# A change to a kernel

A Trainium2 kernel in raw Bass. Each change is traced through the code before it is run; then its result is given, and at the end why.

## The inputs

From the reference program:

~~~python
D_MODEL = 1024
BATCH = 1
SEQ = 256
DEPTH = 1
CHUNK = 64
N_META = 16
BLOCK = math.gcd(N_META, CHUNK)
N_MIXERS = 2
N_LAYERS_A = (DEPTH + N_MIXERS - 1) // N_MIXERS
N_LAYERS_B = DEPTH // N_MIXERS
EPS = 1e-6
D_FF = 2816
A_HEADS = 8
A_DK = D_MODEL // 2 // A_HEADS
A_DV = D_MODEL // A_HEADS
A_CONV = 4
A_QK = A_HEADS * A_DK
A_V = A_HEADS * A_DV
A_COLS = 2 * A_QK + 2 * A_V + 2 * A_HEADS
B_HEADS = 8
B_DK = 128
B_DV = D_MODEL // B_HEADS
B_F = B_HEADS * B_DK
B_I = B_HEADS * B_DV
B_COLS = 2 * B_F + 2 * B_I
DEPTH_2 = 2
HEAD_DIM = 64
N_ATT_HEADS = 8
ATT_WIDTH = N_ATT_HEADS * HEAD_DIM
N_CONV_GROUPS = 8
CONV_WIDTH = 512
MIX_WIDTH = ATT_WIDTH + CONV_WIDTH
IN_COLS = 4 * ATT_WIDTH + 4 * CONV_WIDTH
CONV_K = 3
DILATED_CONFIGS = ((128, 1), (512, 4), (2048, 16))
NUM_BUCKETS = 32
MAX_DISTANCE = 1024
Q_BLOCK = 128
_drawn_inputs = setup_inputs
def setup_inputs(seed=0):
    out = dict(first_inputs(seed))
    for name, value in second_inputs(seed + 1).items():
        if name != "x":
            out[name + "_2"] = value
    return out
def setup_inputs(seed=0):
    import zlib
    import numpy as np
    out = dict(_drawn_inputs(seed))
    spreads = {}
    factors = {'a_conv_b': 3.932, 'rel_bias_2': 3.425, 'post_norm_g_2': 4.11}
    for name, (base, spread) in spreads.items():
        noise = np.random.default_rng([zlib.crc32(name.encode()), seed]).standard_normal(out[name].shape)
        drawn = base * np.exp(spread * noise) if base else spread * noise
        out[name] = __import__('jax').numpy.asarray(drawn.astype(out[name].dtype))
    for name, factor in factors.items():
        out[name] = (out[name] * factor).astype(out[name].dtype)
    return out
~~~

## The kernel

This version passes the check below. Parts that the changes do not touch are left out, as marked.

~~~python
from contextlib import ExitStack
import numpy as np
import concourse.bass as bass
from concourse import mybir
F32 = mybir.dt.float32
F32R = mybir.dt.float32r
ALU = mybir.AluOpType
ACT = mybir.ActivationFunctionType
AX_X = mybir.AxisListType.X
P = 128
D = 1024
KT = D // P
S = 256
NMETA = 16
T = S + NMETA
DFF = 2816
NF = DFF // P
# ... lines 18 to 36 left out
C_ID = 0
# ... lines 38 to 58 left out
    mult = (np.abs(rel) <= 64).astype(np.float64) + (rel % 4 == 0) + (rel % 16 == 0)
# ... lines 60 to 65 left out
        self.handle, self.count, self.at = handle, 0, {}
def tick(signal, event):
    signal.count += 1
    signal.at[event] = signal.count
    return signal.handle, 1
# ... lines 71 to 76 left out
def build(nc, xT, wst, wada, vec, cst, tab, rb, outT):
    ctx = ExitStack()
    with ctx:
        def sb(name, shape, dt=F32, c=ctx):
            return c.enter_context(nc.sbuf_tensor(name, shape, dt))
# ... lines 82 to 86 left out
        u1 = sb("u1", [P, KT, T], F32R)
        u2 = sb("u2", [P, KT, T], F32R)
# ... lines 89 to 97 left out
        rst2 = sb("rst2", [P, 4])
# ... lines 99 to 103 left out
        mod = sb("mod", [P, 48])
        part = sb("part", [P, 96])
        G2 = sb("G2", [P, 2, KT])
# ... lines 107 to 114 left out
        ps = ctx.enter_context(nc.psum_tensor("ps", [P, 8, 512], F32))
        drt = nc.dram_tensor("bias_rows", [NH, 512], F32)
        h1, h2, acc, adr, hf, si = [], [], [], [], [], []
        ax = None
        for n in (T, S):
# ... lines 120 to 127 left out
            if ax is None:
# ... lines 129 to 140 left out
                rows = sb("rows", [8, 4, S], F32, ax)
# ... lines 142 to 149 left out
        for l in range(2):
            lx = ExitStack()
            qk.append(sb(f"qk{l}", [P, 8, S], F32, lx))
            Vt.append(sb(f"Vt{l}", [P, 2, 512], F32, lx))
            sg.append(sb(f"sg{l}", [P, 4, S], F32, lx))
            Sb.append(sb(f"Sb{l}", [P, 4, 2, S], F32, lx))
            PT.append(sb(f"PT{l}", [P, 2, 2, S], F32, lx))
            st_.append(sb(f"st{l}", [P, 4, 6], F32, lx))
            at_.append(sb(f"at{l}", [P, 2, S], F32, lx))
            cu.append(sb(f"cu{l}", [P, S + 2], F32, lx))
            cw_.append(sb(f"cw{l}", [P, 5, S], F32, lx))
            m1.append(sb(f"m1{l}", [P, 8, S], F32R, lx))
# ... lines 162 to 167 stand in the diff
                last_side = sb("last_side", [P, 2, CH], F32R, lx)
                lx.close()
        ident = cs[:, C_ID:C_ID + 128]
        ones = cs[:, C_ONE:C_ONE + 128]
        mk = cs[:, C_MASK:C_MASK + 272]
        r0 = tmp[:, 2, :]
# ... lines 174 to 182 left out
        ygf, hTf, vrow, tmf = flat(yg), flat(hT), flat(pair), flat(tmp)
        grow = flat(sq)[:, 0:D]
        C_F, C_A = (0, 99), 66
        C_QK, C_G, C_V = (165, 209), (177, 217), ((173, 174, 175, 176), (202, 204, 206, 208))
# ... lines 187 to 214 left out
        def signal(name):
            signals.append(Signal(ctx.enter_context(nc.semaphore(name))))
            return signals[-1]
        s_raw = [signal(f"raw_landed{i}") for i in range(NRAW)]
        s_adr = [signal(f"adr_landed{i}") for i in range(NADR)]
        s_x = [signal(f"x_landed{i}") for i in range(4)]
        s_vec, s_cst, s_msk, s_fold = signal("vec_landed"), signal("cst_landed"), signal("msk_landed"), signal("fold_landed")
        s_tab, s_rb, s_brow, s_btile = signal("tab_landed"), signal("rb_landed"), signal("bias_stored"), signal("bias_landed")
        s_out = signal("out_stored")
        s_proj, s_colsum, s_spread, s_ada = signal("proj_done"), signal("colsum_done"), signal("spread_done"), signal("ada_summed")
# ... lines 225 to 230 stand in the diff
        s_zp, s_qkA, s_gact, s_sw, s_exp, s_osq = signal("zp_copied"), signal("qk_made"), signal("log_gate"), signal("sw_exp"), signal("exp_made"), signal("out_squared")
        s_hsq, s_vrow0 = signal("h_squared"), signal("first_v_rows")
        s_split, s_u2, s_h2, s_y2 = signal("w2_made"), signal("u2_made"), signal("h2_made"), signal("y2_made")
        s_dz, s_wts, s_cact, s_gh, s_first, s_acc, s_part, s_mod = signal("dz_made"), signal("wts_made"), signal("cact_made"), signal("gh_made"), signal("x_squares"), signal("ada_added"), signal("ada_folded"), signal("mod_made")
        s_hy, s_stat, s_scaled, s_hd, s_tmp, s_G = signal("hy_made"), signal("norm_step"), signal("y_scaled"), signal("h_added_dve"), signal("tmp_made"), signal("gains_made")
        s_zero, s_cv, s_gate, s_acol, s_swm, s_swd, s_den, s_og = signal("zp_zeroed"), signal("conv_tap"), signal("gate_step"), signal("acol_made"), signal("sw_masked"), signal("sw_weighted"), signal("den_step"), signal("og_times_y")
        s_sb, s_max, s_rec, s_cu, s_tap, s_fin = signal("sb_made"), signal("max_made"), signal("rec_made"), signal("cu_zeroed"), signal("tap_made"), signal("out_made")
        s_vrow1 = signal("second_v_rows")
        s_eps, s_one, s_xacc, s_pow, s_bias, s_accy, s_accg = signal("eps_set"), signal("ones_set"), signal("x_sq_added"), signal("pow_made"), signal("bias_row"), signal("sq_added"), signal("sqg_added")
        s_hp, s_pad, s_nrm, s_m2, s_cp = signal("h_added_pool"), signal("pads_set"), signal("p_normalised"), signal("m2_made"), signal("conv_gated")
        counting = [True]
        bank = {}
        last_of = {}
        def at(s, event):
            return s.at.get(event, 1) if counting[0] else s.at[event]
        def read(key):
            b, k = bank[key]
            return s_bank[b].handle, k
        def reading(key):
            return s_bank[bank[key][0]].handle, 1
        def bank_of(key):
            return bank[key][0]
        def tensor(e):
            rot, spare, uses = [0], [], [0] * 8
            def place(key, b=None):
                if b is None:
                    b = spare.pop() if spare else rot[0] % 4
                    rot[0] += b < 4
                if uses[b]:
                    e.wait_ge(s_bank[b].handle, uses[b])
                uses[b] += 1
                bank[key] = (b, uses[b])
                return b
# ... lines 264 to 269 left out
            def block(key, c, x1, x2, n, mid=None, where=KT - 2):
# ... lines 271 to 276 left out
                m.then_inc(*tick(s_proj, key))
                last_of[c] = key
            def dense(count):
                for _ in range(count):
                    e.matmul(ps[:, 4, 0:256], dz[:, 0:128], dz[:, :], start=True, stop=True)
# ... lines 282 to 284 left out
            def head(keys, c, x1, x2, n, high, low, order=range(KT), fill=6, hook=None):
                e.wait_ge(s_split.handle, c + len(keys))
                b_ = [place(key) for key in keys]
                dense(fill)
                for i, kt in enumerate(order):
                    if hook:
                        hook(i)
                    o = kt * P
                    last = i == KT - 1
                    e.wait_ge(*high(kt))
                    if last:
                        e.wait_ge(*low(kt))
                        for j, b in enumerate(b_):
                            m = products(ps[:, b, 0:n], c + j, kt, x1[:, kt, :], x2[:, kt, :], False, True)
                            m.then_inc(*tick(s_proj, keys[j]))
                            last_of[c + j] = keys[j]
                        break
                    for j, b in enumerate(b_):
                        e.matmul(ps[:, b, 0:n], PLACE[c + j][0][:, o:o + P], x1[:, kt, :], start=i == 0, stop=False)
                        e.matmul(ps[:, b, 0:n], PLACE[c + j][1][:, o:o + P], x1[:, kt, :], start=False, stop=False)
                    e.wait_ge(*low(kt))
                    for j, b in enumerate(b_):
                        e.matmul(ps[:, b, 0:n], PLACE[c + j][0][:, o:o + P], x2[:, kt, :], start=False, stop=False)
                if len(keys) == 4:
                    spare.append(7)
# ... lines 310 to 321 left out
            def u_of(s):
                return (lambda k: (s_u1.handle, at(s_u1, (s, k)))), (lambda k: (s_u2.handle, at(s_u2, (s, k))))
# ... lines 324 to 329 left out
            def first_stage():
                x1, x2 = u1[:, :, :], u2[:, :, :]
# ... lines 332 to 371 left out
            def ffn_out(f, s, n):
                t, c = 0, C_F[f] + 2 * NF - 1
                for j in range(KT):
                    key = ("out", s, j)
                    b = place(key)
                    for kt in range(NF):
# ... lines 378 to 388 left out
                        if kt == NF - 1:
                            m.then_inc(*tick(s_proj, key))
                            last_of[c] = key
                        elif t % 8 == 7:
                            m.then_inc(*tick(s_proj, ("chunk", c)))
# ... lines 394 to 405 left out
            def mixer_out(s, c, x1, x2, high, low, order, hook=None):
                keys = [("out", s, j) for j in range(KT)]
# ... lines 408 to 425 left out
                column_sums(5, hyg[:, 1, :], S, W_TWO, SUM_C, False, True).then_inc(*tick(s_colsum, ("sumc", s)))
            def both_scales(s, n, rows_of_gains=False):
                if rows_of_gains:
                    gain_rows(0, 0)
                    dense(1)
                e.wait_ge(s_pow.handle, at(s_pow, ("r1", s)))
# ... lines 432 to 442 stand in the diff
                for j in range(4):
                    k = 4 * half + j
                    m = e.transpose(ps[:, b, 128 * j:128 * j + 128], GP2[:, l, k:k + 1].broadcast_to([P, P]), ident)
                m.then_inc(*tick(s_grow, (l, half)))
            def rows_of_h(t):
                for k in range(KT):
                    if k % 4 == 0:
                        b = place(("hrow", t, k // 4), 4 + 2 * t + k // 4)
# ... lines 451 to 454 left out
            def rows_to_features(t, hf):
                e.wait_ge(*((s_vrow1.handle, at(s_vrow1, t)) if hf else (s_vrow0.handle, at(s_vrow0, t))))
                b = place(("ut", t, hf), bank_of(("tok", 0, t, hf)))
                for j in range(4):
                    o = 512 * hf + 128 * j
                    m = e.transpose(ps[:, b, 128 * j:128 * j + 128], vrow[:, o:o + 128], ident)
                m.then_inc(*tick(s_utr, (t, hf)))
            def mlstm():
                x1, x2 = u1[:, :, :], u2[:, :, :]
                c = C_A
                def v_transpose(h):
                    e.wait_ge(*read(("v", h)))
# ... lines 467 to 489 left out
                def sums_over_keys(h):
                    e.wait_ge(*read(("score", h)))
                    if h == NH - 1:
                        e.wait_ge(*read(("vt", h)))
# ... lines 494 to 499 left out
                def output(h):
                    e.wait_ge(*read(("num", h)))
# ... lines 502 to 505 left out
                keys = [("gates",)] + [(x, j) for j in range(8) for x in ("qk", "v")]
# ... lines 507 to 537 left out
            def second_stage():
                x1, x2 = u1[:, :, 0:S], u2[:, :, 0:S]
# ... lines 540 to 546 left out
                keys = [("in", 1, i) for i in range(2 * NF)]
# ... lines 548 to 550 left out
            def attention(l):
                x1, x2 = u1[:, :, 0:S], u2[:, :, 0:S]
                def scores(k):
                    e.wait_ge(*read(("qk", l, 4 + k)))
# ... lines 555 to 561 left out
                def transposes(h):
                    e.wait_ge(s_nrm.handle, at(s_nrm, (l, h, 1)))
                    b = place(("pt", l, h), 5)
                    for j in range(2):
                        for t in range(2):
                            m = e.transpose(ps[:, b, S * j + 128 * t:S * j + 128 * t + 128],
                                            Sb[l][:, h % 4, t, 128 * j:128 * j + 128], ident)
                    m.then_inc(*tick(s_ptr, (l, h)))
                def values(k):
                    e.wait_ge(*read(("pt", l, 2 * k + 1)))
                    b = place(("o", l, k), 6)
                    for j in range(2):
                        for i in range(2):
                            h, hp = 2 * k + i, 64 * i
                            m = e.matmul(ps[hp:hp + 64, b, 0:S], Vt[l][:, j, 64 * h:64 * h + 64], PT[l][:, i, j, :],
                                         start=j == 0, stop=j == 1, skip_group_check=True)
                    m.then_inc(*tick(s_val, (l, k)))
                def value_step(b, kt, t):
                    c = C_V[l][kt // 2]
                    e.wait_ge(s_split.handle, c + 1)
                    a, bw = (w[:, 512 * (kt % 2):512 * (kt % 2) + 512] for w in PLACE[c])
# ... lines 583 to 595 stand in the diff
                    for kt in range(KT):
                        for t in range(2):
                            m = value_step(b_[t], kt, t)
                        if kt % 2:
                            m.then_inc(*tick(s_proj, ("V", 0, kt // 2)))
                            last_of[C_V[0][kt // 2]] = ("V", 0, kt // 2)
                else:
                    for t in range(2):
                        b = place(("V", 1, t), 5 + t)
                        for kt in range(KT):
                            m = value_step(b, kt, t)
                        m.then_inc(*tick(s_proj, ("V", 1, t)))
                        if t == 0:
                            gain_rows(1, 0)
# ... lines 610 to 615 stand in the diff
                    k, p_ = i // 4, i % 4
                    if p_ in (0, 1) and 0 < k < 5:
                        transposes(2 * k - 2 + p_)
                    if p_ == 0 and k < 4:
                        scores(k)
                    if p_ == 3 and 0 < k:
                        values(k - 1)
# ... lines 623 to 629 stand in the diff
                    for hf in range(2):
                        a, b = (w[:, 512 * hf:512 * hf + 512] for w in PLACE[C_OUT[l][i]])
                        key = ("tok", l, t, hf)
                        out = ps[:, place(key) if i == 0 else bank_of(key), :]
# ... lines 634 to 639 stand in the diff
                for i in range(KT):
                    e.wait_ge(s_split.handle, C_OUT[l][i] + 1)
                    products_of(i, 0)
                    if i < early:
# ... lines 644 to 654 stand in the diff
            mlstm()
            second_stage()
            ffn_out(1, "f1", S)
            both_scales("f1", S, True)
            for l in range(2):
                attention(l)
                token_outputs(l)
        def scalar(e):
            made = [0]
            def split_to(c):
                while made[0] <= min(c, NCHUNK - 1):
# ... lines 666 to 668 left out
                    if k in BEFORE:
                        e.wait_ge(s_proj.handle, at(s_proj, last_of[BEFORE[k]]))
                    e.copy(PLACE[k][0], raw[:, k % NRAW, :]).then_inc(*tick(s_upper, k))
            def proj(key):
                e.wait_ge(s_proj.handle, at(s_proj, key))
            def out_of(key, n=S):
                return ps[:, bank_of(key), 0:n]
            def first_input():
                e.wait_ge(s_vec.handle, 16)
                e.activation(tmp[:, 0, 0:8], vc[:, V_C:V_C + 8], ACT.Tanh, scale=0.5).then_inc(*tick(s_tanh, "c"))
                split_to(0)
                for k in range(KT):
                    e.wait_ge(s_x[k // 2].handle, 16)
                    e.mul(u1[:, k, :], hT[:, k, :], norm_gain(0, k)).then_inc(*tick(s_u1, ("f0", k)))
                split_to(1)
                for k in range(KT):
# ... lines 685 to 694 left out
                    e.activation(dst, hT[:, k, :], ACT.Square).then_inc(*tick(s_sq, ("x", k)))
                split_to(6)
            def ffn_in(f, n):
                c0 = C_F[f]
                def upper(j):
                    e.wait_ge(*read(("in", f, 2 * j + 1)))
                    e.copy(h1[f][:, j, :], hf[f][:, j % 2, :]).then_inc(*tick(s_h1, (f, j)))
                for j in range(NF):
# ... lines 703 to 706 left out
                    e.wait_ge(*read(("in", f, 2 * j)))
# ... lines 708 to 711 left out
            def ffn_out(f, s, n):
                t, c = 0, C_F[f] + 2 * NF - 1
                for j in range(KT):
# ... lines 715 to 719 left out
                    if j == 0:
                        if f == 0:
                            e.wait_ge(s_gh.handle, at(s_gh, 1))
                        e.activation(sqa[:, 0, 0:n], src, ACT.Square).then_inc(*tick(s_sq, (s, 0)))
# ... lines 724 to 765 left out
            def mlstm():
# ... lines 767 to 796 left out
                e.activation(emc[:, :, :], ps[:, 6, 32:48].rearrange("p (t h) -> p t h", h=8), ACT.Exp,
                             scale=-1.0).then_inc(*reading(("gt",)))
# ... lines 799 to 840 left out
            def attention(l):
                def tanh_of(key, before):
# ... lines 843 to 845 left out
                    e.activation(cw_[l][:, 4, :], out_of(key), ACT.Tanh, scale=0.5).then_inc(*tick(s_tanh, key))
                def split_mix(k, src):
                    e.copy(m1[l][:, k, :], src).then_inc(*tick(s_m1, (l, k)))
                def value_copy(t):
                    e.copy(Vt[l][:, t, :], ps[:, 5 + t, :]).then_inc(*reading(("V", l, t)))
# ... lines 851 to 857 left out
                for j in range(8):
# ... lines 859 to 862 left out
                    e.copy(qk[l][:, j, :], ps[:, b, S - 1::-1] if j < 4 else ps[:, b, 0:S]).then_inc(*reading(("qk", l, j)))
# ... lines 864 to 868 left out
                def transposes(h):
# ... lines 870 to 872 left out
                    e.copy(PT[l][:, h % 2, :, :], ps[:, 5, :].rearrange("p (j q) -> p j q", q=S)).then_inc(
# ... lines 874 to 882 left out
                for i in range(21):
# ... lines 884 to 888 left out
                    if p_ == 3 and 0 < k:
                        e.wait_ge(*read(("o", l, k - 1)))
# ... lines 891 to 901 left out
                    elif p_ == 0:
                        proj(key)
                        if k > 1:
                            e.wait_ge(*read(("g", l, i - 3)))
                        e.copy(cw_[l][:, 0, :], out_of(key)).then_inc(*reading(key))
            def squares_of_rows(l, t, hf):
                y = (hTf if l else ygf)[:, 1024 * t + 512 * hf:1024 * t + 512 * hf + 512]
                proj(("tok", l, KT - 1, t, hf))
                e.activation(y, ps[:, bank_of(("tok", l, t, hf)), :], ACT.Square, scale=1.0 / 32,
                             accum_out=sums[:, 2 * t + hf:2 * t + hf + 1]).then_inc(*tick(s_osq, (l, t, hf)))
            def next_input():
                def rows(t):
# ... lines 914 to 936 stand in the diff
                gain_rows(1)
            def token_outputs():
                split_to(NCHUNK - 1)
                for t in range(2):
                    for hf in range(2):
                        squares_of_rows(1, t, hf)
            def shift_of(l):
                return lambda k: mod[:, 24 * l + k:24 * l + k + 1]
# ... lines 945 to 947 left out
            normalised("f0", T, None)
            mlstm()
            weighed()
            split_to(C_F[1] + NW - 1)
            e.wait_ge(s_spread.handle, at(s_spread, ("r1", "a")))
            ffn_in(1, S)
# ... lines 954 to 959 stand in the diff
            attention(1)
            token_outputs()
        def vector(e):
            made, added = [0], [0]
            def split_to(c):
                while made[0] <= min(c, NCHUNK - 1):
# ... lines 966 to 969 left out
                    e.tensor_tensor(b, raw[:, k % NRAW, :], a.bitcast(F32), ALU.subtract).then_inc(*tick(s_split, k))
            def proj(key):
                e.wait_ge(s_proj.handle, at(s_proj, key))
            def out_of(key, n=S):
                return ps[:, bank_of(key), 0:n]
            def ada_step(f):
# ... lines 976 to 982 left out
                else:
                    e.wait_ge(s_acc.handle, at(s_acc, k - 3))
                    e.scalar_tensor_tensor(a, w, x, a, ALU.mult, ALU.add).then_inc(*tick(s_acc, k))
            def ada_fold(f, third):
# ... lines 987 to 991 left out
                e.tensor_reduce(part[:, 32 * third:32 * third + 32], tr[:, a].rearrange("p (c f) -> p c f", f=32), AX_X,
                                ALU.add).then_inc(*tick(s_part, (f, third)))
            def modulation(l):
# ... lines 995 to 999 left out
                m.then_inc(*reading(("ada", l)))
            def gain_weight(col, g, n=1):
                return e.scalar_tensor_tensor(wts[:, col + 1:col + 2 * n:2], g, 1.0 / D, g, ALU.mult, ALU.mult)
            def layer_gains(l):
                e.wait_ge(*read(("ada", l)))
                e.scalar_tensor_tensor(G2[:, l, :], mod[:, 24 * l + 8:24 * l + 16], 1.0,
                                       vc[:, V_PRE + 8 * l:V_PRE + 8 * l + 8], ALU.add, ALU.mult).then_inc(*tick(s_G, ("G", l)))
                e.tensor_tensor(GP2[:, l, :], mod[:, 24 * l + 16:24 * l + 24], vc[:, V_POST + 8 * l:V_POST + 8 * l + 8],
                                ALU.mult).then_inc(*tick(s_G, ("GP", l)))
            def first_input():
                e.wait_ge(s_eps.handle, 1)
                e.tensor_copy(dz[:, :], eps3[:, 0:1].broadcast_to([P, 256])).then_inc(*tick(s_dz, 0))
                e.wait_ge(s_one.handle, at(s_one, "sst"))
                e.wait_ge(s_tanh.handle, at(s_tanh, "c"))
                e.scalar_tensor_tensor(tmp[:, 1, 0:8], tmp[:, 0, 0:8], 1.0, vc[:, V_C:V_C + 8], ALU.add, ALU.mult).then_inc(
# ... lines 1015 to 1020 left out
                e.memset(wts[:, :], 1.0 / D).then_inc(*tick(s_wts, "one"))
                e.wait_ge(s_wts.handle, at(s_wts, "one"))
                e.memset(wts[:, 1:2], 2.0 / D).then_inc(*tick(s_wts, "two"))
# ... lines 1024 to 1029 left out
                for k in range(KT):
                    e.wait_ge(s_u1.handle, at(s_u1, ("f0", k)))
                    e.scalar_tensor_tensor(u2[:, k, :], hT[:, k, :], norm_gain(0, k), u1[:, k, :].bitcast(F32), ALU.mult,
                                           ALU.subtract).then_inc(*tick(s_u2, ("f0", k)))
                split_to(2)
                for k in (6, 7):
# ... lines 1036 to 1038 left out
                    e.tensor_tensor(sq[:, k % 4, :], sq[:, (k - 1) % 4, :], sq[:, k % 4, :], ALU.add).then_inc(
# ... lines 1040 to 1043 left out
                e.tensor_scalar(sst[0:16, 2:3], ps[0:16, 7, 4:5], EPS, None, ALU.add).then_inc(*reading(("sum", "x")))
                e.wait_ge(*read(("sum", "x")))
# ... lines 1046 to 1049 left out
                e.tensor_copy(r0, ps[:, 6, 0:T]).then_inc(*reading(("r1", "x")))
            def ffn_in(f, n):
                c0 = C_F[f]
                def lower(j):
                    e.wait_ge(s_h1.handle, at(s_h1, (f, j)))
                    e.tensor_tensor(h2[f][:, j, :], hf[f][:, j % 2, :], h1[f][:, j, :].bitcast(F32), ALU.subtract).then_inc(
                        *tick(s_h2, (f, j)))
                for j in range(NF):
# ... lines 1058 to 1064 left out
                    if j == 0:
                        e.wait_ge(*read(("r1", "x") if f == 0 else ("r2", "a")))
                    e.tensor_tensor(zg[:, i, 0:n], out_of(kg, n), r0[:, 0:n], ALU.mult).then_inc(*reading(kg))
# ... lines 1068 to 1071 left out
                    e.tensor_tensor(hf[f][:, i, :], si[f][:, i, :], out_of(ku, n), ALU.mult).then_inc(*reading(ku))
# ... lines 1073 to 1075 left out
            def products_with_h(s, j, n):
# ... lines 1077 to 1082 left out
                e.wait_ge(*read(("out", s, j)))
# ... lines 1084 to 1088 left out
                e.tensor_tensor(sqa[:, 2, 0:n], sqa[:, 2, 0:n], hyg[:, j % 2, 0:n], ALU.add).then_inc(
                    *tick(s_hy, (s, "sum", j)))
            def ffn_out(f, s, n):
                for j in range(KT):
                    split_to(C_F[f] + 2 * NF + (NF * j + NF - 1) // 8 + NW - 1)
                    while j < 4 and 0 < added[0] % 24 < (17, 20, 22, 24)[j]:
                        ada_step(f)
                    if 3 <= j < 6:
# ... lines 1097 to 1102 stand in the diff
            def mixer_out(s, c):
                for j in range(KT):
                    if j > 2:
                        split_to(c + j + NW - 1)
                    products_with_h(s, j, S)
            def first_scale(s, n, eps_of):
# ... lines 1109 to 1123 left out
                m.then_inc(*reading(("sum", s)))
            def second_scale(s, n):
# ... lines 1126 to 1128 left out
                e.wait_ge(*read(("sum", s)))
# ... lines 1130 to 1132 left out
                m.then_inc(*reading(("sumc", s)))
                e.wait_ge(*read(("sumc", s)))
                e.tensor_scalar(msh[:, 0:len(tt)], msq[:, 0:len(tt)], EPS, None, ALU.max).then_inc(*tick(s_stat, ("max", s)))
            def scaled(s, k, n):
                m = e.tensor_tensor(yg[:, k, 0:n], yg[:, k, 0:n], ps[:, 6, 0:n], ALU.mult)
                if k == KT - 1:
                    m.then_inc(*reading(("r1", s)))
                else:
                    m.then_inc(*tick(s_scaled, (s, k)))
            def h_added(s, k, n):
                h = hT[:, k, OFF[s]:OFF[s] + n]
                e.wait_ge(s_scaled.handle, at(s_scaled, (s, k)))
                e.tensor_tensor(h, h, yg[:, k, 0:n], ALU.add).then_inc(*tick(s_hd, (s, k)))
            def normalised(s, nxt, n, gain, shift, eps_of):
                first_scale(s, n, eps_of)
                second_scale(s, n)
                def lower(k):
                    e.wait_ge(s_u1.handle, at(s_u1, (nxt, k)))
                    t, u = tmp[:, k % 4, 0:n], u1[:, k, 0:n].bitcast(F32)
                    if shift is None:
                        e.tensor_tensor(u2[:, k, 0:n], t, u, ALU.subtract).then_inc(*tick(s_u2, (nxt, k)))
                    else:
                        e.scalar_tensor_tensor(u2[:, k, 0:n], t, shift(k), u, ALU.add, ALU.subtract).then_inc(
                            *tick(s_u2, (nxt, k)))
                e.wait_ge(s_spread.handle, at(s_spread, ("r1", s)))
                e.wait_ge(*read(("out", s, KT - 1)))
# ... lines 1159 to 1181 left out
            def mlstm():
# ... lines 1183 to 1286 left out
                def lower(h):
                    e.wait_ge(s_y1.handle, at(s_y1, h))
                    e.tensor_tensor(y2[:, h, :], og[:, h, :], y1[:, h, :].bitcast(F32), ALU.subtract).then_inc(
                        *tick(s_y2, h))
# ... lines 1291 to 1330 left out
            def attention(l):
# ... lines 1332 to 1354 left out
                def values(k):
# ... lines 1356 to 1358 left out
                    e.wait_ge(*read(("g", l, k)))
                    e.scalar_tensor_tensor(at_[l][:, k % 2, :], sg[l][:, k, :], 0.5, ps[:, 6, S - 1::-1], ALU.mult,
                                           ALU.mult).then_inc(*reading(("o", l, k)))
                for i in range(20):
# ... lines 1363 to 1371 left out
                    if i < 4:
                        e.wait_ge(s_tanh.handle, at(s_tanh, key))
                        e.scalar_tensor_tensor(sg[l][:, i, :], cw_[l][:, 4, :], 1.0, out_of(key), ALU.add,
                                               ALU.mult).then_inc(*reading(key))
                        continue
                    j = k - 1
                    if p_ == 1:
                        proj(key)
                        e.wait_ge(*read(("g", l, i - 1)))
                        e.tensor_tensor(cu[l][:, 1:S + 1], cw_[l][:, 0, :], out_of(key), ALU.mult).then_inc(*reading(key))
                        e.wait_ge(*read(key))
                        e.tensor_scalar(cw_[l][:, 1, :], cu[l][:, 0:S], tap_of(l, 0, j), None, ALU.mult).then_inc(
                            *tick(s_tap, (l, j, 0)))
                        for tap in (1, 2):
                            e.wait_ge(s_tap.handle, at(s_tap, (l, j, tap - 1)))
                            e.scalar_tensor_tensor(cw_[l][:, 1, :], cu[l][:, tap:S + tap], tap_of(l, tap, j), cw_[l][:, 1, :],
                                                   ALU.mult, ALU.add).then_inc(*tick(s_tap, (l, j, tap)))
                    elif p_ == 2:
# ... lines 1390 to 1393 left out
                        e.scalar_tensor_tensor(cw_[l][:, 2, :], cw_[l][:, 1, :], 0.5, out_of(key), ALU.mult,
                                               ALU.mult).then_inc(*reading(key))
                    elif p_ == 3:
# ... lines 1397 to 1399 left out
                        e.scalar_tensor_tensor(cw_[l][:, 3, :], cw_[l][:, 4, :], 1.0, out_of(key), ALU.add,
                                               ALU.mult).then_inc(*reading(key))
            def weighed_rows(l, t, hf, gy):
                e.wait_ge(*read(("grow", l, hf)))
                e.wait_ge(s_osq.handle, at(s_osq, (l, t, hf)))
                e.tensor_tensor(gy, ps[:, bank_of(("tok", l, t, hf)), :], grow[:, 512 * hf:512 * hf + 512],
                                ALU.mult).then_inc(*reading(("tok", l, t, hf)))
            def row_scale(l, t):
                e.wait_ge(s_osq.handle, at(s_osq, (l, t, 1)))
                e.scalar_tensor_tensor(sst[:, t:t + 1], sums[:, 2 * t:2 * t + 1], EPS, sums[:, 2 * t + 1:2 * t + 2], ALU.add,
                                       ALU.add).then_inc(*tick(s_stat, ("tok", l, t)))
            def next_input():
                def h_of(t, hf):
                    return ygf[:, 1024 * t + 512 * hf:1024 * t + 512 * hf + 512]
                def rows(t):
                    e.wait_ge(s_pow.handle, at(s_pow, ("r1", "l0", t)))
                    for hf in range(2):
                        e.wait_ge(s_hrow.handle, at(s_hrow, (t, hf)))
# ... lines 1418 to 1458 stand in the diff
                    gy = [hTf[:, 1024 * t + 512 * hf:1024 * t + 512 * hf + 512] for hf in range(2)]
                    weighed_rows(1, t, 0, gy[0])
                    row_scale(1, t)
                    weighed_rows(1, t, 1, gy[1])
                    e.wait_ge(s_pow.handle, at(s_pow, ("r1", "l1", t)))
                    for hf in range(2):
                        e.wait_ge(*read(("tok", 1, t, hf)))
                        e.scalar_tensor_tensor(gy[hf], gy[hf], rst[:, t:t + 1],
                                               ygf[:, 1024 * t + 512 * hf:1024 * t + 512 * hf + 512], ALU.mult,
                                               ALU.add).then_inc(*tick(s_fin, (t, hf)))
            first_input()
            ffn_in(0, T)
            ffn_out(0, "f0", T)
            normalised("f0", "a", T, lambda k: norm_gain(2, k), None, eps0)
            mlstm()
            weighed()
# ... lines 1475 to 1481 stand in the diff
            attention(1)
            token_outputs()
        def gpsimd(e):
            def first_input():
                e.memset(eps3[:, :], -0.5).then_inc(*tick(s_eps, 0))
# ... lines 1487 to 1493 left out
                for k in range(1, 5):
# ... lines 1495 to 1497 left out
                    e.tensor_tensor(sqa[:, 0, :], sqa[:, 0, :], sq[:, k % 4, :], ALU.add).then_inc(*tick(s_xacc, k))
                e.wait_ge(*read(("sum", "x")))
# ... lines 1500 to 1507 left out
            def squares(s, n):
                for j in range(1, KT - 1):
# ... lines 1510 to 1512 left out
                    e.tensor_tensor(sqa[:, 0, 0:n], sqa[:, 0, 0:n], sq[:, j % 4, 0:n], ALU.add).then_inc(
# ... lines 1514 to 1517 left out
                    e.tensor_tensor(sqa[:, 1, 0:n], sqa[:, 1, 0:n], sqg[:, j % 2, 0:n], ALU.add).then_inc(
# ... lines 1519 to 1523 left out
            def second_power(s, n):
                nt = len(sum_tiles(n))
                e.wait_ge(s_stat.handle, at(s_stat, ("max", s)))
                e.tensor_tensor(rst2[:, 0:nt], msh[:, 0:nt], eps3[:, 0:nt], ALU.pow).then_inc(*tick(s_pow, ("r2", s)))
            def h_added(s, n, ks):
                for k in ks:
                    h = hT[:, k, OFF[s]:OFF[s] + n]
                    e.wait_ge(*(read(("r1", s)) if k == KT - 1 else (s_scaled.handle, at(s_scaled, (s, k)))))
                    e.tensor_tensor(h, h, yg[:, k, 0:n], ALU.add).then_inc(*tick(s_hp, (s, k)))
# ... lines 1533 to 1536 left out
            def attention(l):
# ... lines 1538 to 1543 left out
                def split_mix(k, src):
                    e.wait_ge(s_m1.handle, at(s_m1, (l, k)))
                    e.tensor_tensor(m2[l][:, k, :], src, m1[l][:, k, :].bitcast(F32), ALU.subtract).then_inc(
# ... lines 1547 to 1658 left out
def kernel(x, meta_tokens, norm_gains, ffn_w_in, ffn_w_out, a_w_in, a_conv_w, a_conv_b, a_gate_b, a_w_out,
# ... lines 1660 to 1681 left out
    parts = ffn_chunks(0)
# ... lines 1683 to 1723 left out
~~~

## The check

Each version is built for the chip and then run in the instruction-level simulator with its race detector on. The run must end, and the outputs must be finite and agree with the reference within bounds. A version can fail by a data race, a semaphore race, a deadlock, NaN or inf, wrong values, a read of memory that it has not written, or a refusal by the build. The simulator fills memory that was never written with NaN and refuses most reads of bytes that still belong to an earlier tile.

## Change 1, to the kernel above

~~~diff
--- before.py
+++ after.py
@@ -162,6 +162,7 @@
             m2.append(sb(f"m2{l}", [P, 8, S], F32R, lx))
             if l == 0:
                 side = sb("side", [P, 3, 2, CH], F32R, lx)
+                g2row = sb("g2row", [P, D], F32, lx)
             lx.close()
             if l == 0:
                 sb("over_qk_Vt_sg", [P, 16, S], F32, lx)
@@ -225,6 +226,7 @@
         s_vtr, s_gtr, s_mask, s_score = signal("v_transposed"), signal("gates_transposed"), signal("mask_spread"), signal("scores_done")
         s_num, s_ytr, s_ptr, s_val = signal("numerators_done"), signal("y_transposed"), signal("p_transposed"), signal("values_done")
         s_grow, s_hrow, s_utr = signal("gain_rows_done"), signal("h_rows_done"), signal("u_transposed")
+        s_hg, s_g2row = signal("h_weighed"), signal("g2_rows_made")
         s_bank = [signal(f"bank{b}_read") for b in range(8)]
         s_upper, s_u1, s_h1, s_si = signal("w1_made"), signal("u1_made"), signal("h1_made"), signal("silu_made")
         s_sq, s_sqg, s_tanh, s_y1, s_m1 = signal("sq_made"), signal("sqg_made"), signal("tanh_made"), signal("y1_made"), signal("m1_made")
@@ -432,11 +434,20 @@
                 spread(("r1", s), 6, n, rst)
                 if rows_of_gains:
                     gain_rows(0, 1)
-                    dense(3)
+                    rows_of_g2(0)
                 else:
                     dense(6)
                 e.wait_ge(s_pow.handle, at(s_pow, ("r2", s)))
                 spread(("r2", s), 5, n, rst2)
+                if rows_of_gains:
+                    rows_of_g2(1)
+            def rows_of_g2(half):
+                b = place(("g2row", half), (4, 7)[half])
+                e.wait_ge(s_G.handle, at(s_G, ("G", 1)))
+                for j in range(4):
+                    k = 4 * half + j
+                    m = e.transpose(ps[:, b, 128 * j:128 * j + 128], G2[:, 1, k:k + 1].broadcast_to([P, P]), ident)
+                m.then_inc(*tick(s_grow, ("g2", half)))
             def gain_rows(l, half):
                 b = place(("grow", l, half))
                 e.wait_ge(s_G.handle, at(s_G, ("GP", l)))
@@ -583,13 +594,16 @@
                     for i, (xx, ww) in enumerate(((x1, a), (x1, bw), (x2, a))):
                         if l == 1:
                             s = s_u2 if xx is x2 else s_u1
-                            e.wait_ge(s.handle, at(s, ("l1", t, kt // 4)))
+                            if xx is x2 and kt % 4 == 3:
+                                e.wait_ge(*read(("ut", t, kt // 4)))
+                            else:
+                                e.wait_ge(s.handle, at(s, ("l1", t, kt)))
                         m = e.matmul(ps[:, b, :], xx[:, kt, 128 * t:128 * t + 128], ww, start=kt == 0 and i == 0,
                                      stop=kt == 7 and i == 2)
                     return m
                 keys = [("qk", l, j) for j in range(8)]
                 if l == 0:
-                    head(keys[:4], C_QK[0], x1, x2, S, *u_of("l0"))
+                    head(keys[:4], C_QK[0], x1, x2, S, *u_of("l0"), fill=2)
                     for j in range(4, 8):
                         block(keys[j], C_QK[0] + j, x1, x2, S)
                     b_ = [place(("V", 0, t), 5 + t) for t in range(2)]
@@ -610,6 +624,7 @@
                             rows_to_features(1, 0)
                             rows_to_features(1, 1)
                             gain_rows(1, 1)
+                            dense(4)
                     for j in range(8):
                         block(keys[j], C_QK[1] + j, x1, x2, S)
                 for i in range(21):
@@ -623,7 +638,7 @@
                     if i < 20:
                         block(("g", l, i), C_G[l] + i, x1, x2, S)
             def token_outputs(l):
-                def products_of(i, t):
+                def products_of(i, t, between=None):
                     kt = ORDER[i]
                     e.wait_ge(s_m2.handle, at(s_m2, (l, kt)))
                     x, y = (m_[l][:, kt, 128 * t:128 * t + 128] for m_ in (m1, m2))
@@ -634,6 +649,8 @@
                         e.matmul(out, x, a, start=i == 0, stop=False)
                         e.matmul(out, x, b, start=False, stop=False)
                         e.matmul(out, y, a, start=False, stop=i == KT - 1).then_inc(*tick(s_proj, ("tok", l, i, t, hf)))
+                        if between and not hf:
+                            between()
                     if t:
                         last_of[C_OUT[l][i]] = ("tok", l, i, 1, 1)
                 early = KT - NW
@@ -644,11 +661,11 @@
                         products_of(i, 1)
                     if l == 0 and i in (early - 1, 5):
                         rows_of_h(i // 5)
+                def first_half_back():
+                    rows_to_features(0, 0)
+                    rows_to_features(0, 1)
                 for i in range(early, KT):
-                    products_of(i, 1)
-                    if l == 0 and i == KT - 2:
-                        rows_to_features(0, 0)
-                        rows_to_features(0, 1)
+                    products_of(i, 1, first_half_back if l == 0 and i == KT - 1 else None)
             first_stage()
             ffn_out(0, "f0", T)
             both_scales("f0", T)
@@ -914,23 +931,26 @@
                     for hf in range(2):
                         e.wait_ge(*read(("hrow", t, hf)))
                         if t:
-                            e.wait_ge(s_utr.handle, at(s_utr, (0, hf)))
-                        e.activation(vrow[:, 512 * hf:512 * hf + 512], ygf[:, 1024 * t + 512 * hf:1024 * t + 512 * hf + 512], ACT.Square, scale=1.0 / 32,
+                            e.wait_ge(s_hsq.handle, at(s_hsq, (0, hf)))
+                        e.activation(tmf[:, 512 * hf:512 * hf + 512], ygf[:, 1024 * t + 512 * hf:1024 * t + 512 * hf + 512],
+                                     ACT.Square, scale=1.0 / 32,
                                      accum_out=sums[:, 4 + 2 * t + hf:5 + 2 * t + hf]).then_inc(*tick(s_hsq, (t, hf)))
+                    e.wait_ge(s_hg.handle, at(s_hg, (t, 0)))
                     e.wait_ge(s_pow.handle, at(s_pow, ("r2", "l0", t)))
-                    e.mul(vrow[:, 0:512], ygf[:, 1024 * t:1024 * t + 512], rst2[:, t:t + 1]).then_inc(*tick(s_vrow0, t))
+                    e.mul(vrow[:, 0:512], vrow[:, 0:512], rst2[:, t:t + 1]).then_inc(*tick(s_vrow0, t))
                 def upper(t, hf):
-                    e.wait_ge(*read(("ut", t, hf)))
-                    e.copy(u1[:, 4 * hf:4 * hf + 4, 128 * t:128 * t + 128],
-                           tmf[:, 512 * hf:512 * hf + 512].rearrange("p (k t) -> p k t", t=128)).then_inc(
-                        *tick(s_u1, ("l1", t, hf)))
+                    e.wait_ge(s_utr.handle, at(s_utr, (t, hf)))
+                    for j in range(4):
+                        k = 4 * hf + j
+                        e.activation(u1[:, k, 128 * t:128 * t + 128], ps[:, bank_of(("ut", t, hf)), 128 * j:128 * j + 128],
+                                     ACT.Identity, bias=mod[:, 24 + k:25 + k]).then_inc(*tick(s_u1, ("l1", t, k)))
                 squares_of_rows(0, 0, 0)
                 squares_of_rows(0, 0, 1)
                 rows(0)
+                squares_of_rows(0, 1, 0)
                 upper(0, 0)
-                squares_of_rows(0, 1, 0)
+                squares_of_rows(0, 1, 1)
                 upper(0, 1)
-                squares_of_rows(0, 1, 1)
                 rows(1)
                 upper(1, 0)
                 upper(1, 1)
@@ -954,6 +974,10 @@
             ffn_out(1, "f1", S)
             gain_rows(0)
             normalised("f1", S, shift_of(0))
+            for half in range(2):
+                e.wait_ge(s_grow.handle, at(s_grow, ("g2", half)))
+                e.copy(g2row[:, 512 * half:512 * half + 512], ps[:, bank_of(("g2row", half)), :]).then_inc(
+                    *reading(("g2row", half)))
             attention(0)
             split_to(C_V[1][3])
             next_input()
@@ -1097,6 +1121,8 @@
                         ada_fold(f, j - 3)
                     if j == 6:
                         modulation(f)
+                        if f == 1:
+                            layer_gains(1)
                     if j == 2 and f == 1:
                         layer_gains(0)
                     products_with_h(s, j, n)
@@ -1418,41 +1444,48 @@
                         e.wait_ge(*read(("tok", 0, t, hf)))
                         e.scalar_tensor_tensor(h_of(t, hf), h_of(t, hf), rst[:, t:t + 1], ps[:, bank_of(("hrow", t, hf)), :],
                                                ALU.mult, ALU.add).then_inc(*reading(("hrow", t, hf)))
+                        if t:
+                            lower(0, 6 + hf)
+                def weighed_h(t, hf):
+                    e.wait_ge(*read(("hrow", t, hf)))
+                    e.wait_ge(*read(("g2row", hf)))
+                    if t:
+                        e.wait_ge(s_utr.handle, at(s_utr, (0, hf)))
+                    e.tensor_tensor(vrow[:, 512 * hf:512 * hf + 512], h_of(t, hf), g2row[:, 512 * hf:512 * hf + 512],
+                                    ALU.mult).then_inc(*tick(s_hg, (t, hf)))
+                def second_rows(t):
+                    weighed_h(t, 0)
                     e.wait_ge(s_hsq.handle, at(s_hsq, (t, 1)))
                     e.scalar_tensor_tensor(msh[:, t:t + 1], sums[:, 4 + 2 * t:5 + 2 * t], EPS, sums[:, 5 + 2 * t:6 + 2 * t],
                                            ALU.add, ALU.add).then_inc(*tick(s_stat, ("h", t)))
+                    weighed_h(t, 1)
+                    e.wait_ge(s_hg.handle, at(s_hg, (t, 1)))
                     e.wait_ge(s_pow.handle, at(s_pow, ("r2", "l0", t)))
-                    e.tensor_scalar(vrow[:, 512:1024], h_of(t, 1), rst2[:, t:t + 1], None, ALU.mult).then_inc(
+                    e.tensor_scalar(vrow[:, 512:1024], vrow[:, 512:1024], rst2[:, t:t + 1], None, ALU.mult).then_inc(
                         *tick(s_vrow1, t))
-                def with_gains(t, hf):
-                    e.wait_ge(s_utr.handle, at(s_utr, (t, hf)))
-                    if t:
-                        e.wait_ge(s_u2.handle, at(s_u2, ("l1", 0, hf)))
-                    b = bank_of(("ut", t, hf))
-                    for j in range(4):
-                        k = 4 * hf + j
-                        m = e.tensor_scalar(tmf[:, 512 * hf + 128 * j:512 * hf + 128 * j + 128],
-                                            ps[:, b, 128 * j:128 * j + 128], G2[:, 1, k:k + 1], mod[:, 24 + k:25 + k],
-                                            ALU.mult, ALU.add)
-                    m.then_inc(*reading(("ut", t, hf)))
-                def lower(t, hf):
-                    a, b = (x[:, 4 * hf:4 * hf + 4, 128 * t:128 * t + 128] for x in (u1, u2))
-                    e.wait_ge(s_u1.handle, at(s_u1, ("l1", t, hf)))
-                    e.tensor_tensor(b, tmf[:, 512 * hf:512 * hf + 512].rearrange("p (k t) -> p k t", t=128), a.bitcast(F32),
-                                    ALU.subtract).then_inc(*tick(s_u2, ("l1", t, hf)))
-                for t in range(2):
-                    weighed_rows(0, t, 0, h_of(t, 0))
-                    if t:
-                        lower(0, 1)
-                        row_scale(0, t)
-                    weighed_rows(0, t, 1, h_of(t, 1))
-                    if not t:
-                        row_scale(0, t)
-                    rows(t)
-                    with_gains(t, 0)
-                    with_gains(t, 1)
-                    lower(t, 0)
-                lower(1, 1)
+                def lower(t, k):
+                    key, o = ("ut", t, k // 4), 128 * (k % 4)
+                    a, b = (x[:, k, 128 * t:128 * t + 128] for x in (u1, u2))
+                    e.wait_ge(s_u1.handle, at(s_u1, ("l1", t, k)))
+                    e.scalar_tensor_tensor(b, ps[:, bank_of(key), o:o + 128], mod[:, 24 + k:25 + k], a.bitcast(F32), ALU.add,
+                                           ALU.subtract).then_inc(
+                        *(reading(key) if k % 4 == 3 else tick(s_u2, ("l1", t, k))))
+                weighed_rows(0, 0, 0, h_of(0, 0))
+                weighed_rows(0, 0, 1, h_of(0, 1))
+                row_scale(0, 0)
+                rows(0)
+                second_rows(0)
+                weighed_rows(0, 1, 0, h_of(1, 0))
+                for k in range(4):
+                    lower(0, k)
+                row_scale(0, 1)
+                weighed_rows(0, 1, 1, h_of(1, 1))
+                lower(0, 4)
+                lower(0, 5)
+                rows(1)
+                second_rows(1)
+                for k in range(KT):
+                    lower(1, k)
             def token_outputs():
                 split_to(NCHUNK - 1)
                 for t in range(2):
@@ -1475,7 +1508,6 @@
             ffn_in(1, S)
             ffn_out(1, "f1", S)
             normalised("f1", "l0", S, lambda k: G2[:, 0, k:k + 1], lambda k: mod[:, k:k + 1], eps0)
-            layer_gains(1)
             attention(0)
             split_to(C_V[1][3])
             next_input()
~~~

### Trace

Step 1. The hunks, in order.
- Adds `g2row` [P, 1024] F32 after `side` on the layer 0 stack.
- Adds semaphores `s_hg`, `s_g2row`.
- `both_scales`: `dense(3)` becomes `rows_of_g2(0)`, and `rows_of_g2(1)` follows the r2 spread. The banks are 4 and 7.
- `value_step`: waits per kt, with `read(("ut", ...))` at kt % 4 == 3 for x2.
- Layer 0 head: `fill=2`. `dense(4)` is added after `gain_rows(1, 1)`.
- `token_outputs`: the first half's back transposes move between hf 0 and hf 1 of the last product.
- ACT: squares are dumped to `tmf`, `vrow` is scaled in place, and `upper` reads PSUM four times with bias `mod`. It copies the g2 rows after `normalised("f1", ...)`.
- DVE: `layer_gains(1)` moves to j == 6. `weighed_h`, `second_rows` and the per-k `lower` are new.

Step 2. Does `g2row` collide in SBUF with layer 1? With CH = 1024 (the width implied by the 512-column halves), layer 0 in bytes is qk 8192, Vt 4096, sg 4096, Sb 8192, PT 4096, st 96, at 2048, cu 1032, cw 5120, m1 8192, m2 8192, side 24576, which is 77928. `g2row` follows, from about 77928 to about 82024. Layer 1 starts at 0 again, since `lx.close()` follows `over_qk_Vt_sg` and `last_side`, which lies at 16384. Layer 1's tensors through m2 end at about 53352, and `last_side` ends at 24576. Both end below `g2row` and do not overlap it. The total against the SBUF limit cannot be formed, since other allocations are left out.

Step 3. Is G2[:, 1] written before the transposes? `layer_gains(1)` waits `read(("ada", 1))`, which `modulation(1)` increments, then ticks `("G", 1)`. `rows_of_g2` waits `at(s_G, ("G", 1))`. All s_G ticks come from DVE in the order layer 0, layer 1. Closed by that wait.

Step 4. Which instructions touch bank 4 after `rows_of_g2(0)`? `place(("g2row", 0), 4)` waits for earlier registered uses, and four transposes fill columns 0:512. The reader is ACT: `e.copy(g2row[:, 0:512], ps[:, 4, :])`, after the whole of `normalised("f1", S, shift_of(0))`. Meanwhile PE does the r2 spread (bank 5), `rows_of_g2(1)` (bank 7), then `attention(0)`, which calls `head(keys[:4], C_QK[0], ..., fill=2)`.
The head runs `e.wait_ge(s_split.handle, c + len(keys))`, places four keys, then `dense(2)`:
`e.matmul(ps[:, 4, 0:256], dz[:, 0:128], dz[:, :], start=True, stop=True)`.
That writes bank 4 columns 0:256, exactly the first two transposed blocks, and `dense` calls neither `place` nor any wait.

Step 5. Does another wait in front of that `dense(2)` order it after the ACT copy?
- `place(key)` without b uses `rot[0] % 4`, so banks 0 to 3, or a spare 7. The spare can be popped only after being appended by an earlier four-key head, and later placements consume it. If a spare 7 did remain, its wait would cover g2row half 1 and so the copy. The first `place` after such a head pops it, and the `ffn_out` outputs alone make eight such calls, so none remains.
- Waits on banks 0 to 3 cover the f1 outputs and the `grow` rows. ACT reads the latter in `gain_rows(0)`, before `normalised` in its program.
- `s_split` must reach 165 + 4 = 169, i.e. chunk 168. DVE's `ffn_out` splits to 99 + 44 + (22*7+21)//8 + NW - 1 = 164 + NW. With (154 + 21)//8 = 21 the first terms give 164, then NW - 1 is added.

Step 6. Correction to the last count: the bound is 163 + NW, so chunk 168 is made in `ffn_out` for NW of 5 or more. NW is not printed. For a smaller NW, splits may stand in the omitted part of `normalised`. The head consumes u1 and u2 per kt as `normalised` makes them, after its four weight chunks are ready, so these are meant to precede u1. A saving order would need ACT to make chunk 168 only inside `attention(0)`, and no printed line shows that.
The u waits in the head, `e.wait_ge(*high(kt))`, come after `dense(fill)`, so they do not protect the bank either. Even u1 at the last k does not imply the g2 copy, which follows it on ACT. On the printed lines the PE write and ACT read are unordered, and the write probably lands first, leaving products of `dz` in `g2row` columns 0:256.

Step 7. The old code had `fill=6` here without harm to g2 rows, because none lived in bank 4. The added `dense(4)` in layer 1 is different: it follows `rows_to_features(1, 1)`, which waits `s_vrow1` for t = 1, after the reads of hrow(0, 0) in bank 4. That one is ordered.

Step 8. Is half 1 in bank 7 safe? The head appends 7 to `spare` and the next `place` waits `uses[7]`, which includes `reading(("g2row", 1))`. Bank 7 is ordered.

Step 9. Do `upper` and `lower` meet in one bank? ACT issues k = 0..3 reads of bank_of(("ut", t, 0)) with no wait between. DVE's `lower(t, 0)` starts on `s_u1` of k = 0 and reads columns 0:128 while ACT may be reading 128:256. The Trainium skill's PSUM page says that a ScalarE read against a VectorE read in one bank and quadrant raises PSUM_COLLISION, disjoint columns included. This is a second conflict; before, only DVE read that bank. It can recur for k = 4..7 and t = 1.

Step 10. Do the missing s_u2 ticks hang PE? k = 3 and 7 increment the bank instead, and `value_step` waits `read(("ut", t, kt // 4))` exactly there. The count is reached once per use, so PE proceeds.

Step 11. Is there a cycle around `between`? PE finishes tok(0, 7, 1, 0), then needs vrow0(0) and vrow1(0). Those need rows(0), `second_rows(0)` and g2row, none of which needs tok t = 1, hf 1. ACT's `squares_of_rows(0, 1, 0)` has its product already. DVE's `row_scale(0, 1)` comes after lowers 0..3, and ACT's second square comes after `upper(0, 0)`. No cycle appears.

Step 12. Are the `vrow` rewrites ordered? For t = 1, `weighed_h` waits `s_utr` (0, hf). ACT's in-place mul waits `s_hg` (t, 0), and DVE's waits (t, 1). `tmf` is now a dump written by ACT alone in this phase, with `s_hsq` between its two rounds.

Step 13. Ranking: the bank 4 overwrite by `dense(2)` is met first, at the start of `attention(0)`. The ACT/DVE bank sharing comes later, in `next_input`. The first would also corrupt G2 weights, but the race detector should report the unordered write and read before the final values are compared. The forecast is a data race.

Verdict before the run: it fails with a data race (chance of passing: 12 in 100).

### Result

The version failed with a data race.

~~~text
PsumBankConflict: PSUM bank conflict (core 0): Activation READ(ps) and the earlier PE WRITE(ps) both use PSUM bank 4, partitions 0-31, and nothing orders them: the earlier instruction is PE instruction #4230 and engine Activation is only synchronized with PE instructions through #4224.
Prior Instruction I-5436 :  PE Matmult out=[dt.float32@ps_set+2048:[[4096, 128], [1, 256]]] in=[dt.float32r@dz_set:[[256, 128], [1, 256]], dt.float32r@dz_set:[[256, 128], [1, 128]]] start_tensor_calc=True stop_tensor_calc=True tile_size=(128, 128) tile_position=(0, 0) 
Current Instruction I-10585 : ACT TensorCopy wait:S[gain_rows_done]>=3 out=[dt.float32@g2row_set:[[1024, 128], [1, 512]]] in=[dt.float32@ps_set+2048:[[4096, 128], [1, 512]]]  update:S[bank4_read]++1
~~~

## Trying a fix

Step 4 found it: `dense(2)` is PE #4230 writing bank 4 (`ps` +2048), and I-10585 is ACT's `g2row` copy, ordered only through #4224. The dummy products must leave the bank while it holds data. Step 9's sharing in `lower` needs ACT's fourth read first.

~~~diff
--- before.py
+++ after.py
@@ -604,5 +604,5 @@
                 keys = [("qk", l, j) for j in range(8)]
                 if l == 0:
-                    head(keys[:4], C_QK[0], x1, x2, S, *u_of("l0"), fill=2)
+                    head(keys[:4], C_QK[0], x1, x2, S, *u_of("l0"), fill=0)
                     for j in range(4, 8):
                         block(keys[j], C_QK[0] + j, x1, x2, S)
@@ -1467,5 +1467,5 @@
                     key, o = ("ut", t, k // 4), 128 * (k % 4)
                     a, b = (x[:, k, 128 * t:128 * t + 128] for x in (u1, u2))
-                    e.wait_ge(s_u1.handle, at(s_u1, ("l1", t, k)))
+                    e.wait_ge(s_u1.handle, at(s_u1, ("l1", t, k | 3)))
                     e.scalar_tensor_tensor(b, ps[:, bank_of(key), o:o + 128], mod[:, 24 + k:25 + k], a.bitcast(F32), ALU.add,
                                            ALU.subtract).then_inc(
~~~

With `fill=0` the head writes only banks it placed, so bank 4 keeps the g2 rows until a registered use waits for the copy. `k | 3` makes DVE enter a `ut` bank after ACT's four reads; no `upper` waits on a `lower`, so no cycle arises. The remaining risk is an ordering in left-out lines, or a rounding or buffer-reuse fault in the new `next_input` that the first error hid. Chance of passing: 77 in 100.

The patched version passed the check.

The run confirms that the two edits together end the reported conflict; neither was tested alone, and the patched version was not run on a chip. By the code, `fill=0` is the edit that removes the reported conflict, and `k | 3` removes only the sharing of step 9. The patch cures the fault. It gives up the head's two filler matmuls and DVE's overlap with ACT's later reads of one `ut` bank. "no `upper` waits on a `lower`" holds only for direct waits: `upper(1, 0)` follows `rows(1)`, which comes after `lower(0, 5)` on DVE. No cycle results.

## Why change 1 failed

In this kernel `place` makes PE wait for the earlier registered uses of a bank, and `dense` writes bank 4 without `place` and without a wait of its own; this rule comes from the code. Before the change no g2 rows lived there, so the fill harmed nothing. A chip would be harmed too: the products of `dz` can replace gain columns before the copy, and the Trainium skill's PSUM page has a TensorE write and a ScalarE read in one bank and quadrant raise `PSUM_COLLISION`.

The trace in hindsight. Step 4 decided it, with step 5 showing that bank waits do not help; the result confirms both. Step 5 puts the splits of DVE's `ffn_out` at "164 + NW", which is false; the bound is 143 + 21 + NW - 1 = 163 + NW, as step 6 corrected.

Step 6 rested on the unprinted `NW` and omitted split lines. The message settles that doubt: no such order existed. Step 2 assumed CH = 1024.

Step 9's second fault was never run on its own, since the first check stopped before it. The patched version does not have it: `at(s_u1, ("l1", t, k | 3))` makes DVE wait for all four ACT reads of the bank.

To carry over. When a change parks data in a PSUM bank for a later copy, list every write to that bank that does not go through the placement counter, filler matmuls included, and check that each one is ordered either before the data is written or after the copy.
